# A change to a kernel

A Trainium2 kernel in raw Bass for eight cores. Each change is traced through the code before it is run; then its result is given, and at the end why.

## The inputs

From the reference program:

~~~python
D_MODEL = 1024
BATCH = 1
SEQ = 1024
DEPTH = 1
CHUNK = 64
EPS = 1e-6
A_WIDTH = 512
CONV_WIDTH_A = 3
N_HEADS = 8
N_KV_HEADS = 2
HEAD_DIM = 64
WINDOW = 128
WINDOW_CHUNKS = WINDOW // CHUNK
SGU_LEN = 128
SGU_GROUPS = 4
SGU_WIDTH = 512
SGU_GROUP_DIM = SGU_WIDTH // SGU_GROUPS
N_BRANCH = 3
BRANCH_WIDTH = 512
D_FF = 2816
CONV_WIDTH_F = 3
SPLIT_SIZES = (A_WIDTH, A_WIDTH, A_WIDTH,
               N_HEADS * HEAD_DIM, N_KV_HEADS * HEAD_DIM, N_KV_HEADS * HEAD_DIM,
               SGU_WIDTH, SGU_WIDTH,
               N_BRANCH * D_MODEL)
D_IN = sum(SPLIT_SIZES)
SPLIT_POINTS = [int(c) for c in np.cumsum(SPLIT_SIZES)[:-1]]
kernel_name = 'hybrid_gated_conv_swa_sgu_convffn'
_drawn_inputs = setup_inputs
def setup_inputs(seed: int = 0) -> dict:
    key = jax.random.key(seed)
    ks = jax.random.split(key, 17)
    f32 = jnp.float32
    nrm = lambda k, shape, scale: jax.random.normal(k, shape, f32) * scale
    return {
        'x': nrm(ks[0], (BATCH, SEQ, D_MODEL), 1.0),
        'mix_norm_g': 1.0 + nrm(ks[1], (DEPTH, D_MODEL), 0.02),
        'w_in': nrm(ks[2], (DEPTH, D_MODEL, D_IN), D_MODEL ** -0.5),
        'b_in': nrm(ks[3], (DEPTH, D_IN), 0.02),
        'conv_a_w': nrm(ks[4], (DEPTH, CONV_WIDTH_A, A_WIDTH), CONV_WIDTH_A ** -0.5),
        'q_norm_g': 1.0 + nrm(ks[5], (DEPTH, HEAD_DIM), 0.02),
        'k_norm_g': 1.0 + nrm(ks[6], (DEPTH, HEAD_DIM), 0.02),
        'attn_sink': nrm(ks[7], (DEPTH, N_HEADS), 0.5),
        'sgu_norm_g': 1.0 + nrm(ks[8], (DEPTH, SGU_WIDTH), 0.02),
        'sgu_w': nrm(ks[9], (DEPTH, SGU_GROUPS, SGU_LEN, SGU_LEN), SGU_LEN ** -0.5),
        'sgu_b': 1.0 + nrm(ks[10], (DEPTH, SGU_GROUPS, SGU_LEN), 0.02),
        'w_branch': nrm(ks[11], (DEPTH, N_BRANCH, BRANCH_WIDTH, D_MODEL), BRANCH_WIDTH ** -0.5),
        'w_out': nrm(ks[12], (DEPTH, D_MODEL, D_MODEL), D_MODEL ** -0.5),
        'ffn_norm_g': 1.0 + nrm(ks[13], (DEPTH, D_MODEL), 0.02),
        'w_up': nrm(ks[14], (DEPTH, D_MODEL, 2 * D_FF), D_MODEL ** -0.5),
        'conv_f_w': nrm(ks[15], (DEPTH, CONV_WIDTH_F, 2 * D_FF), CONV_WIDTH_F ** -0.5),
        'w_down': nrm(ks[16], (DEPTH, D_FF, D_MODEL), D_FF ** -0.5),
    }
def setup_inputs(seed=0):
    import zlib
    import numpy as np
    out = dict(_drawn_inputs(seed))
    spreads = {}
    factors = {'q_norm_g': 8.0,
     'k_norm_g': 8.0,
     'attn_sink': 8.0,
     'sgu_norm_g': 8.0,
     'sgu_b': 8.0,
     'ffn_norm_g': 4.257}
    for name, (base, spread) in spreads.items():
        noise = np.random.default_rng([zlib.crc32(name.encode()), seed]).standard_normal(out[name].shape)
        drawn = base * np.exp(spread * noise) if base else spread * noise
        out[name] = __import__('jax').numpy.asarray(drawn.astype(out[name].dtype))
    for name, factor in factors.items():
        out[name] = (out[name] * factor).astype(out[name].dtype)
    return out
~~~

## The kernel

This version passes the check below.

~~~python
from contextlib import ExitStack
import concourse.bass as bass
from concourse import mybir
F32 = mybir.dt.float32
F32R = mybir.dt.float32r
ALU = mybir.AluOpType
ACT = mybir.ActivationFunctionType
AX_X = mybir.AxisListType.X
CORES = 8
P = 128
SEQ = 1024
D = 1024
KD = D // P
BR = 512
KB = BR // P
OWN = SEQ // CORES
FRAME = 2 * OWN
HALO = 2
W = HALO + OWN
WA = 2 * HALO + OWN
T2 = FRAME - W
HD = 64
CHUNK = 64
SG = 4
SVV = BR + P
FF_TILES = 22
EPS = 1e-6
TILES = 10
BLOCK = KD * P
RING = 8
SPLIT = 3
DOWN_LAG = 2
C_MIX, C_FFN, C_BIAS = 0, 8, 16
N_BIAS = 45
C_CONVF = C_BIAS + N_BIAS
C_CONVA = C_CONVF + 2 * FF_TILES * 3
C_QG = C_CONVA + KB * 3
C_KG, C_SGU, C_SINK, C_MASK = C_QG + 1, C_QG + 2, C_QG + 6, C_QG + 16
C_HEADS = C_QG + 17
C_IDENT = C_HEADS + P
N_CONST = C_IDENT + P
Z_K, Z_Q, Z_U, Z_A, Z_GA, Z_GC, Z_GB, Z_OUT, Z_UP = 0, 1, 5, 9, 21, 37, 53, 69, 77
Z_END = Z_UP + 2 * FF_TILES
BIAS_OF = {Z_K: 0, Z_Q: 1, Z_U: 5, Z_GC: 9, Z_A: 17, Z_GA: 29, Z_GB: 37}
ACT_READS = list(range(Z_U, Z_A)) + list(range(Z_A, Z_GA, 3)) + list(range(Z_GA, Z_OUT, 2))
DVE_READS = [z for z in range(Z_END) if z not in ACT_READS]
DOWN_UNITS = FF_TILES // 2
SVV_UNITS = 3
STREAM = [("kq", i) for i in range(3)] + [("u", i) for i in range(2)] + [("a", i) for i in range(6)]
STREAM += [("svv", i) for i in range(SVV_UNITS)]
for _stage in ("ga", "gc", "gb"):
    STREAM += [(_stage, i) for i in range(KD)]
STREAM += [("out", i) for i in range(KD // 2)]
for _r in range(FF_TILES):
    STREAM += [("up", _r)]
    if _r % 2 == 0:
        STREAM += [("down", _r // 2)]
POOL_SPLITS = [0]
UNIT = {name: n for n, name in enumerate(STREAM)}
def unit_of(z):
    for z0, stage in ((Z_UP, "up"), (Z_OUT, "out"), (Z_GB, "gb"), (Z_GC, "gc"), (Z_GA, "ga"), (Z_A, "a"), (Z_U, "u"),
                      (Z_K, "kq")):
        if z >= z0:
            return UNIT[stage, (z - z0) // 2], (z - z0) % 2 * BLOCK
LAST_Z = {unit_of(z)[0]: z for z in range(Z_END)}
class Count:
    def __init__(self):
        self.n = 0
    def up(self):
        self.n += 1
        return self.n
def hybrid_layer(nc, x, w_kq, w_svv, w_u, w_gc, w_a, w_ga, w_gb, w_out, w_up, w_down, const, rows, sgu_wt,
                 alibi, out):
    with ExitStack() as ctx:
        def sb(name, shape, dt=F32):
            return ctx.enter_context(nc.sbuf_tensor(name, shape, dt))
        def sem(name):
            return ctx.enter_context(nc.semaphore(name))
        ring = sb("ring", [P, RING, 2 * BLOCK])
        split_hi = sb("split_hi", [P, SPLIT * 2 * BLOCK], F32R)
        split_lo = sb("split_lo", [P, SPLIT * 2 * BLOCK], F32R)
        const_sb = sb("const_sb", [P, N_CONST])
        rows_sb = sb("rows_sb", [P, SVV + SG * W])
        sgu_wt_sb = sb("sgu_wt_sb", [P, SG, P])
        ones = sb("ones", [P, P])
        eps = sb("eps", [P, 1])
        power = sb("power", [P, 1])
        xt = sb("xt", [P, KD, FRAME])
        rms_x = sb("rms_x", [P, FRAME])
        rs_x = sb("rs_x", [P, FRAME])
        h = sb("h", [P, KD, FRAME])
        k_own = sb("k_own", [P, 2, FRAME])
        q_main = sb("q_main", [P, 2, 4, CHUNK])
        q_halo = sb("q_halo", [P, P])
        q_scale = sb("q_scale", [P, 1])
        sv = sb("sv", [P, 2, SVV])
        sumsq = sb("sumsq", [P, 2])
        meansq = sb("meansq", [P, 2])
        rs_sv = sb("rs_sv", [P, 2])
        v_mid = sb("v_mid", [P, P])
        u = sb("u", [P, SG, W])
        sgu = sb("sgu", [P, SG, W])
        y_c = sb("y_c", [P, KB, W])
        peak = sb("peak", [P, TILES])
        sink_e = sb("sink_e", [P, TILES])
        denom = sb("denom", [P, TILES])
        y_b = sb("y_b", [P, KB, W])
        y_a = sb("y_a", [P, KB, W])
        merged = sb("merged", [P, KD, W])
        x1 = sb("x1", [P, KD, W])
        rms_x1 = sb("rms_x1", [P, W])
        rs_x1 = sb("rs_x1", [P, W])
        parts_hi = sb("parts_hi", [P, FF_TILES * OWN], F32R)
        parts_lo = sb("parts_lo", [P, FF_TILES * OWN], F32R)
        h_hi = parts_hi[:, 0:KD * FRAME].rearrange("p (k t) -> p k t", k=KD)
        h_lo = parts_lo[:, 0:KD * FRAME].rearrange("p (k t) -> p k t", k=KD)
        act_hi = parts_hi[:, :].rearrange("p (k t) -> p k t", k=FF_TILES)
        act_lo = parts_lo[:, :].rearrange("p (k t) -> p k t", k=FF_TILES)
        probs = sb("probs", [P, TILES * P])
        x1_sq = h[:, :, 0:W]
        xg = ring[:, RING - 1, :].rearrange("p (k t) -> p k t", k=KD)
        a_c, a_ch = (t[:, :, :].rearrange("p k t -> p (k t)")[:, 0:KB * WA].rearrange("p (j t) -> p j t", j=KB)
                     for t in (merged, x1))
        scratch = sb("scratch", [P, 4 * FRAME + 4 * 4 * W])
        place = [0]
        def short(n):
            place[0] += n
            assert place[0] <= scratch.shape[1]
            return scratch[:, place[0] - n:place[0]]
        x_sq = short(KD * FRAME).rearrange("p (k t) -> p k t", k=KD)
        place[0] = 0
        k_raw, k_sq, rms_k, rs_k = (short(FRAME) for _ in range(4))
        q_raw, q_sq, rms_q, rs_q = (short(4 * W) for _ in range(4))
        place[0] = 0
        probs_t = short(TILES * P)
        gate = short(4 * W).rearrange("p (j t) -> p j t", j=4)
        prod = short(2 * W).rearrange("p (j t) -> p j t", j=2)
        place[0] = 0
        x1_g = short(KD * W).rearrange("p (k t) -> p k t", k=KD)
        x1_rows = short(D)
        up_g, up_v = (short(2 * W).rearrange("p (s t) -> p s t", s=2) for _ in range(2))
        conv_g, conv_v = (short(2 * OWN).rearrange("p (s t) -> p s t", s=2) for _ in range(2))
        psum = ctx.enter_context(nc.psum_tensor("psum", [P, 8, 512], F32))
        def bank(n, width):
            return psum[:, n, 0:width]
        def banks(first, width):
            n = (width + 511) // 512
            return psum[:, first:first + n, :].rearrange("p a b -> p (a b)")[:, 0:width]
        def col(c):
            return const_sb[:, c:c + 1]
        def bias(z0, i):
            return col(C_BIAS + BIAS_OF[z0] + i)
        ident = const_sb[:, C_IDENT:C_IDENT + P]
        head_ones = const_sb[:, C_HEADS:C_HEADS + P]
        unit_in = [sem(f"unit_in{n}") for n in range(RING)]
        x_in = [sem(f"x_in{n}") for n in range(4)]
        const_in = sem("const_in")
        rows_in = sem("rows_in")
        sgu_wt_in = sem("sgu_wt_in")
        alibi_in = sem("alibi_in")
        k_in = sem("k_in")
        heads_in = sem("heads_in")
        out_done = sem("out_done")
        made = sem("made")
        masked = sem("masked")
        x_squared = sem("x_squared")
        x_gained = sem("x_gained")
        x_added = sem("x_added")
        x_summed = sem("x_summed")
        x_rooted = sem("x_rooted")
        x_scale = sem("x_scale")
        h_ready = sem("h_ready")
        h_split = sem("h_split")
        split_hi_done = sem("split_hi_done")
        split_done = sem("split_done")
        pool_split = sem("pool_split")
        z_done = sem("z_done")
        act_read = sem("act_read")
        dve_read = sem("dve_read")
        qk_biased = sem("qk_biased")
        qk_squared = sem("qk_squared")
        qk_summed = sem("qk_summed")
        qk_rooted = sem("qk_rooted")
        k_ready = sem("k_ready")
        q_ready = sem("q_ready")
        sv_done = sem("sv_done")
        sv_biased = sem("sv_biased")
        sv_gelu = sem("sv_gelu")
        sv_squared = sem("sv_squared")
        sv_mean = sem("sv_mean")
        sv_scale = sem("sv_scale")
        sv_ready = sem("sv_ready")
        v_ready = sem("v_ready")
        mixed = sem("mixed")
        mix_read = sem("mix_read")
        y_c_ready = sem("y_c_ready")
        scored = sem("scored")
        scores_read = sem("scores_read")
        shifted = sem("shifted")
        exps = sem("exps")
        probs_ready = sem("probs_ready")
        probs_turned = sem("probs_turned")
        probs_t_ready = sem("probs_t_ready")
        attended = sem("attended")
        y_b_ready = sem("y_b_ready")
        merge_add = sem("merge_add")
        x1_squared = sem("x1_squared")
        x1_added = sem("x1_added")
        x1_summed = sem("x1_summed")
        x1_rooted = sem("x1_rooted")
        x1_gained = sem("x1_gained")
        x1_turned = sem("x1_turned")
        x1_rows_ready = sem("x1_rows_ready")
        conv_done = sem("conv_done")
        silu_done = sem("silu_done")
        act_done = sem("act_done")
        act_hi_done = sem("act_hi_done")
        act_lo_done = sem("act_lo_done")
        down_used = sem("down_used")
        down_done = sem("down_done")
        out_ready = sem("out_ready")
        dve_step = sem("dve_step")
        def read_of(z):
            return (act_read, ACT_READS.index(z) + 1) if z in ACT_READS else (dve_read, DVE_READS.index(z) + 1)
        def split_index(n):
            stage, i = STREAM[n]
            return i if stage == "svv" else SVV_UNITS + i
        def loaded(n):
            return unit_in[n % RING], 16 * (n // RING + 1)
        def split_wait(i):
            if i in POOL_SPLITS:
                return pool_split, POOL_SPLITS.index(i) + 1
            return split_done, i + 1 - sum(p < i for p in POOL_SPLITS)
        def freed(n):
            return split_wait(split_index(n)) if STREAM[n][0] in ("svv", "down") else (z_done, LAST_Z[n] + 1)
        def unit_width(n):
            return KD * SVV - 2 * 2 * BLOCK if STREAM[n] == ("svv", 2) else 2 * BLOCK
        def split_slot(n):
            first = split_index(n) % SPLIT * 2 * BLOCK
            return slice(first, first + unit_width(n))
        block = ctx.enter_context(nc.Block())
        @block.sync
        def _(sp):
            pairs = {"kq": w_kq, "u": w_u, "a": w_a, "out": w_out, "up": w_up, "down": w_down}
            gated = {"gc": w_gc, "ga": w_ga, "gb": w_gb}
            def load(n):
                stage, i = STREAM[n]
                if n >= RING:
                    sp.wait_ge(*freed(n - RING))
                if n == RING - 1:
                    sp.wait_ge(z_done, Z_U)
                    sp.wait_ge(h_ready, KD)
                slot = ring[:, n % RING, :]
                if (stage, i) == ("kq", 2):
                    dst, src = slot[:, 0:BLOCK], w_kq[4]
                elif stage == "svv":
                    dst, src = slot[:, 0:unit_width(n)], w_svv[:, i * 2 * BLOCK:i * 2 * BLOCK + unit_width(n)]
                elif stage in gated:
                    dst, src = slot[:, 0:BLOCK + BR], gated[stage][i]
                else:
                    dst = slot.rearrange("p (b n) -> p b n", b=2)
                    src = pairs[stage][2 * i:2 * i + 2].rearrange("b p n -> p b n")
                sp.dma_start(dst, src).then_inc(unit_in[n % RING], 16)
            def load_x(n):
                sp.dma_start(xt[:, 2 * n:2 * n + 2, :], x[:, 2 * n:2 * n + 2, :]).then_inc(x_in[n], 16)
            load_x(0)
            sp.dma_start(const_sb[:, 0:C_HEADS], const[:, 0:C_HEADS]).then_inc(const_in, 16)
            sp.dma_start(ring[:, 0, 0:BLOCK], w_kq[0]).then_inc(k_in, 16)
            for n in range(1, 4):
                load_x(n)
            sp.dma_start(ring[:, 0, BLOCK:2 * BLOCK], w_kq[1]).then_inc(unit_in[0], 16)
            load(1)
            sp.dma_start(const_sb[:, C_HEADS:N_CONST], const[:, C_HEADS:N_CONST]).then_inc(heads_in, 16)
            for n in range(2, len(STREAM)):
                load(n)
                if STREAM[n] == ("svv", SVV_UNITS - 1):
                    sp.dma_start(rows_sb[:, :], rows.to_broadcast([P, SVV + SG * W])).then_inc(rows_in, 16)
                    sp.dma_start(sgu_wt_sb[:, :, :], sgu_wt).then_inc(sgu_wt_in, 16)
                if STREAM[n] == ("ga", 1):
                    sp.dma_start(probs[:, :], alibi).then_inc(alibi_in, 16)
            for half in range(2):
                cols = slice(half * 512, (half + 1) * 512)
                sp.wait_ge(out_ready, half + 1)
                sp.dma_start(out[:, cols], x1_rows[:, cols]).then_inc(out_done, 16)
            sp.wait_ge(out_done, 32)
        @block.gpsimd
        def _(pool):
            pool.memset(ones[:, :], 1.0).then_inc(made, 1)
            pool.memset(eps[:, :], EPS).then_inc(made, 1)
            pool.memset(power[:, :], -0.5).then_inc(made, 1)
            pool.memset(q_halo[:, :], 0.0).then_inc(made, 1)
            pool.wait_ge(made, 4)
            pool.memset(k_own[HD:P, 0, :], 0.0).then_inc(made, 1)
            pool.wait_ge(made, 5)
            pool.memset(k_own[0:HD, 1, :], 0.0).then_inc(made, 1)
            pool.wait_ge(made, 6)
            def split_unit(n):
                part = split_slot(n)
                pool.wait_ge(split_hi_done, split_index(n) + 1)
                pool.tensor_tensor(split_lo[:, part], ring[:, n % RING, :], split_hi[:, part].bitcast(F32),
                                   ALU.subtract).then_inc(pool_split, 1)
                pool.wait_ge(*split_wait(split_index(n)))
            split_unit(UNIT["svv", 0])
            pool.wait_ge(sgu_wt_in, 16)
            pool.memset(sgu_wt_sb[CHUNK:P, :, 0:CHUNK], 0.0).then_inc(masked, 1)
            pool.wait_ge(masked, 1)
            for grp in range(2):
                pool.wait_ge(sv_squared, grp + 1)
                pool.tensor_scalar(meansq[:, grp:grp + 1], sumsq[:, grp:grp + 1], 1.0 / BR, EPS,
                                   ALU.mult, ALU.add).then_inc(sv_mean, 1)
                pool.wait_ge(sv_mean, grp + 1)
                pool.tensor_tensor(rs_sv[:, grp:grp + 1], meansq[:, grp:grp + 1], power[:, :],
                                   ALU.pow).then_inc(sv_scale, 1)
            pool.wait_ge(sv_biased, 4)
            pool.wait_ge(sv_scale, 2)
            pool.tensor_copy(v_mid[0:HD, :], sv[0:HD, 1, BR:SVV]).then_inc(v_ready, 1)
            pool.wait_ge(v_ready, 1)
            pool.tensor_copy(v_mid[HD:P, :], sv[HD:P, 0, BR:SVV]).then_inc(v_ready, 1)
            pool.wait_ge(v_ready, 2)
            for i in range(1, KD):
                pool.wait_ge(x1_squared, i + 1)
                pool.tensor_tensor(x1_sq[:, 0, :], x1_sq[:, 0, :], x1_sq[:, i, :], ALU.add).then_inc(x1_added, 1)
                pool.wait_ge(x1_added, i)
        @block.scalar
        def _(act):
            def split_unit(n):
                stage, i = STREAM[n]
                act.wait_ge(*loaded(n))
                if stage == "down" and i >= SPLIT:
                    act.wait_ge(down_used, 2 * (i - SPLIT + 1))
                elif stage == "down":
                    act.wait_ge(sv_done, 4)
                act.activation(split_hi[:, split_slot(n)], ring[:, n % RING, 0:unit_width(n)],
                               ACT.Copy).then_inc(split_hi_done, 1)
            def read(z, dst, func, c, width=W):
                act.wait_ge(z_done, z + 1)
                act.activation(dst, bank(z % 4, width), func, bias=col(C_BIAS + c)).then_inc(act_read, 1)
            for n in range(4):
                act.wait_ge(x_in[n], 16)
                act.activation(x_sq[:, 2 * n:2 * n + 2, :], xt[:, 2 * n:2 * n + 2, :], ACT.Square).then_inc(x_squared, 1)
            act.wait_ge(made, 2)
            act.wait_ge(x_summed, 1)
            act.activation(rms_x[:, :], bank(5, FRAME), ACT.Sqrt, bias=eps[:, :], scale=1.0 / D).then_inc(x_rooted, 1)
            act.wait_ge(const_in, 16)
            def add_bias(z, rows_of, squares_of):
                act.wait_ge(*read_of(z))
                act.activation(squares_of, rows_of, ACT.Square, bias=col(C_BIAS + z)).then_inc(qk_squared, 1)
                act.activation(rows_of, rows_of, ACT.Identity, bias=col(C_BIAS + z)).then_inc(qk_biased, 1)
            add_bias(Z_K, k_raw, k_sq)
            act.wait_ge(h_ready, KD)
            act.activation(h_hi, h[:, :, :], ACT.Copy).then_inc(h_split, 1)
            for j in range(4):
                add_bias(Z_Q + j, q_raw[:, j * W:(j + 1) * W], q_sq[:, j * W:(j + 1) * W])
            act.wait_ge(qk_summed, 1)
            act.activation(rms_k, bank(4, FRAME), ACT.Sqrt, bias=eps[:, :], scale=1.0 / HD).then_inc(qk_rooted, 1)
            for g in range(SG):
                read(Z_U + g, u[:, g, :], ACT.Gelu_apprx_tanh, BIAS_OF[Z_U] + g)
            for j in range(KB):
                read(Z_A + 3 * j, a_c[:, j, :], ACT.Identity, BIAS_OF[Z_A] + 3 * j, WA)
                if j == 0:
                    act.wait_ge(qk_summed, 2)
                    act.activation(rms_q.rearrange("p (a b) -> p a b", a=2), psum[:, 6:8, 0:2 * W], ACT.Sqrt,
                                   bias=eps[:, :], scale=1.0 / HD).then_inc(qk_rooted, 1)
                if j == KB - 2:
                    for i in range(SVV_UNITS):
                        split_unit(UNIT["svv", i])
            for grp in range(2):
                rows_v = sv[:, grp, 0:BR]
                act.wait_ge(sv_biased, 2 * grp + 2)
                act.activation(rows_v, rows_v, ACT.Gelu_apprx_tanh).then_inc(sv_gelu, 1)
                act.wait_ge(sv_gelu, grp + 1)
                unused_squares = (y_c, y_b)[grp][:, :, :].rearrange("p j t -> p (j t)")[:, 0:BR]
                act.activation(unused_squares, rows_v, ACT.Square, accum_out=sumsq[:, grp:grp + 1]).then_inc(sv_squared, 1)
            act.wait_ge(q_ready, 8)
            def sigmoid(z0, i, done):
                n = done + i
                if n >= 4:
                    z_before = (Z_GA, Z_GC, Z_GB)[(n - 4) // KD] + 2 * ((n - 4) % KD) + 1
                    act.wait_ge(*read_of(z_before))
                read(z0 + 2 * i, gate[:, n % 4, :], ACT.Sigmoid, BIAS_OF[z0] + i)
            for i in range(KD):
                sigmoid(Z_GA, i, 0)
                if i == 5:
                    act.wait_ge(shifted, 2)
                    act.activation(probs[:, :], probs[:, :], ACT.Exp).then_inc(exps, 1)
                    act.activation(sink_e[:, :], sink_e[:, :], ACT.Exp).then_inc(exps, 1)
            for i in range(KD):
                sigmoid(Z_GC, i, KD)
                if i == 2:
                    act.wait_ge(probs_turned, 1)
                    act.activation(probs_t, banks(4, TILES * P), ACT.Copy).then_inc(probs_t_ready, 1)
            for i in range(KD):
                sigmoid(Z_GB, i, 2 * KD)
            for i in range(KD):
                act.wait_ge(*read_of(Z_OUT + i))
                act.activation(x1_sq[:, i, :], x1[:, i, :], ACT.Square).then_inc(x1_squared, 1)
            act.wait_ge(x1_summed, 1)
            act.activation(rms_x1[:, :], bank(4, W), ACT.Sqrt, bias=eps[:, :], scale=1.0 / D).then_inc(x1_rooted, 1)
            act.wait_ge(x1_turned, 1)
            act.activation(x1_rows[:, :], banks(6, D), ACT.Copy).then_inc(x1_rows_ready, 1)
            split_unit(UNIT["down", 0])
            for r in range(FF_TILES):
                act.wait_ge(conv_done, 2 * r + 1)
                act.activation(conv_g[:, r % 2, :], conv_g[:, r % 2, :], ACT.Silu).then_inc(silu_done, 1)
                act.wait_ge(act_done, r + 1)
                act.activation(act_hi[:, r, :], conv_v[:, r % 2, :], ACT.Copy).then_inc(act_hi_done, 1)
                if r % 2 and r < FF_TILES - 1:
                    split_unit(UNIT["down", (r + 1) // 2])
        @block.vector
        def _(dve):
            n = Count()
            def stepped(instruction):
                instruction.then_inc(dve_step, 1)
                dve.wait_ge(dve_step, n.up())
            def split_unit(m):
                part = split_slot(m)
                dve.wait_ge(split_hi_done, split_index(m) + 1)
                dve.tensor_tensor(split_lo[:, part], ring[:, m % RING, 0:unit_width(m)], split_hi[:, part].bitcast(F32),
                                  ALU.subtract).then_inc(split_done, 1)
            dve.wait_ge(const_in, 16)
            adds = 0
            for c in range(4):
                dve.wait_ge(x_in[c], 16)
                for k in range(2 * c, 2 * c + 2):
                    dve.tensor_scalar(xg[:, k, :], xt[:, k, :], col(C_MIX + k), None, ALU.mult).then_inc(x_gained, 1)
                dve.wait_ge(x_squared, c + 1)
                for k in range(max(2 * c, 1), 2 * c + 2):
                    if adds:
                        dve.wait_ge(x_added, adds)
                    dve.tensor_tensor(x_sq[:, 0, :], x_sq[:, 0, :], x_sq[:, k, :], ALU.add).then_inc(x_added, 1)
                    adds += 1
            dve.tensor_scalar(q_scale[:, :], col(C_QG), HD ** -0.5, None, ALU.mult).then_inc(dve_step, 1)
            n.up()
            dve.wait_ge(x_rooted, 1)
            dve.reciprocal(rs_x[:, :], rms_x[:, :]).then_inc(x_scale, 1)
            dve.wait_ge(x_scale, 1)
            def scale_product(z, dst, width=W):
                dve.wait_ge(z_done, z + 1)
                dve.tensor_tensor(dst, bank(z % 4, width), rs_x[:, FRAME - width:FRAME], ALU.mult).then_inc(dve_read, 1)
            scale_product(Z_K, k_raw, FRAME)
            scale_product(Z_Q, q_raw[:, 0:W])
            dve.wait_ge(x_gained, KD)
            for k in range(KD):
                dve.tensor_tensor(h[:, k, :], xg[:, k, :], rs_x[:, :], ALU.mult).then_inc(h_ready, 1)
            for j in range(1, 4):
                scale_product(Z_Q + j, q_raw[:, j * W:(j + 1) * W])
            dve.wait_ge(h_split, 1)
            dve.wait_ge(h_ready, KD)
            dve.tensor_tensor(h_lo, h[:, :, :], h_hi.bitcast(F32), ALU.subtract).then_inc(h_split, 1)
            dve.wait_ge(qk_rooted, 1)
            stepped(dve.reciprocal(rs_k, rms_k))
            dve.wait_ge(made, 6)
            dve.wait_ge(qk_biased, 1)
            for g in range(2):
                half = slice(g * HD, (g + 1) * HD)
                dve.scalar_tensor_tensor(out=k_own[half, g, :], in0=k_raw[half, :], scalar=const_sb[half, C_KG:C_KG + 1],
                                         in1=rs_k[half, :], op0=ALU.mult, op1=ALU.mult).then_inc(k_ready, 1)
            def norm_q(j):
                dve.wait_ge(qk_rooted, 2)
                dve.wait_ge(qk_biased, 5)
                every = slice(j * W, (j + 1) * W)
                main, halo = slice(j * W + HALO, (j + 1) * W), slice(j * W, j * W + HALO)
                stepped(dve.reciprocal(rs_q[:, every], rms_q[:, every]))
                dve.scalar_tensor_tensor(out=q_main[:, :, j, :], in0=q_raw[:, main].rearrange("p (c t) -> p c t", t=CHUNK),
                                         scalar=q_scale[:, :], in1=rs_q[:, main].rearrange("p (c t) -> p c t", t=CHUNK),
                                         op0=ALU.mult, op1=ALU.mult).then_inc(q_ready, 1)
                dve.scalar_tensor_tensor(out=q_halo[:, j * HALO:(j + 1) * HALO], in0=q_raw[:, halo], scalar=q_scale[:, :],
                                         in1=rs_q[:, halo], op0=ALU.mult, op1=ALU.mult).then_inc(q_ready, 1)
            def taps(dst, src, width, w0, done):
                stepped(dve.tensor_scalar(dst, src[:, 2:2 + width], col(w0 + 2), None, ALU.mult))
                stepped(dve.scalar_tensor_tensor(out=dst, in0=src[:, 1:1 + width], scalar=col(w0 + 1), in1=dst,
                                                 op0=ALU.mult, op1=ALU.add))
                dve.scalar_tensor_tensor(out=dst, in0=src[:, 0:width], scalar=col(w0), in1=dst,
                                         op0=ALU.mult, op1=ALU.add).then_inc(done, 1)
            def branch_a(j):
                z = Z_A + 3 * j
                dve.wait_ge(*read_of(z))
                dve.wait_ge(z_done, z + 2)
                dve.scalar_tensor_tensor(out=a_ch[:, j, :], in0=bank((z + 1) % 4, WA), scalar=bias(Z_A, 3 * j + 1),
                                         in1=a_c[:, j, :], op0=ALU.add, op1=ALU.mult).then_inc(dve_read, 1)
                dve.wait_ge(*read_of(z + 1))
                stepped(dve.tensor_scalar(a_ch[:, j, 0:2 * HALO], a_ch[:, j, 0:2 * HALO], col(C_MASK), None, ALU.mult))
                taps(y_a[:, j, :], a_ch[:, j, :], W, C_CONVA + 3 * j, dve_step)
                dve.wait_ge(dve_step, n.up())
                dve.wait_ge(z_done, z + 3)
                dve.scalar_tensor_tensor(out=y_a[:, j, :], in0=bank((z + 2) % 4, W), scalar=bias(Z_A, 3 * j + 2),
                                         in1=y_a[:, j, :], op0=ALU.add, op1=ALU.mult).then_inc(dve_read, 1)
            for j in range(KB):
                branch_a(j)
                if j in (1, 2):
                    norm_q(j - 1)
                if j == KB - 2:
                    split_unit(UNIT["svv", 1])
                    split_unit(UNIT["svv", 2])
            norm_q(2)
            norm_q(3)
            dve.wait_ge(rows_in, 16)
            for grp in range(2):
                for half in range(2):
                    cols = slice(half * SVV // 2, (half + 1) * SVV // 2)
                    dve.wait_ge(sv_done, 2 * grp + half + 1)
                    dve.tensor_tensor(sv[:, grp, cols], bank(4 + 2 * grp + half, SVV // 2), rows_sb[:, cols],
                                      ALU.add).then_inc(sv_biased, 1)
            tiles = probs[:, :].rearrange("p (a b) -> p a b", b=P)
            sink = const_sb[:, C_SINK:C_SINK + TILES]
            def scale_sv():
                for grp in range(2):
                    dve.wait_ge(sv_scale, grp + 1)
                    dve.wait_ge(sv_squared, grp + 1)
                    dve.tensor_scalar(sv[:, grp, 0:BR], sv[:, grp, 0:BR], rs_sv[:, grp:grp + 1], None,
                                      ALU.mult).then_inc(sv_ready, 1)
            def branch_c():
                for g in range(SG):
                    dve.wait_ge(mixed, 2 * (g // 2) + 2)
                    dve.scalar_tensor_tensor(out=sgu[:, g, :], in0=psum[:, 6 + g // 2, g % 2 * W:(g % 2 + 1) * W],
                                             scalar=col(C_SGU + g), in1=rows_sb[:, SVV + g * W:SVV + (g + 1) * W],
                                             op0=ALU.mult, op1=ALU.add).then_inc(mix_read, 1)
                    dve.wait_ge(mix_read, g + 1)
                    dve.wait_ge(*read_of(Z_U + g))
                    dve.tensor_tensor(y_c[:, g, :], sgu[:, g, :], u[:, g, :], ALU.mult).then_inc(y_c_ready, 1)
            def shift_scores():
                dve.wait_ge(alibi_in, 16)
                dve.wait_ge(scored, 1)
                dve.tensor_tensor(probs[:, :], banks(4, TILES * P), probs[:, :], ALU.add).then_inc(scores_read, 1)
                dve.wait_ge(scores_read, 1)
                stepped(dve.tensor_reduce(peak[:, :], tiles, AX_X, ALU.max))
                stepped(dve.tensor_tensor(peak[:, :], peak[:, :], sink, ALU.max))
                dve.tensor_tensor(tiles, tiles, peak[:, :].unsqueeze(2).to_broadcast([P, TILES, P]),
                                  ALU.subtract).then_inc(shifted, 1)
                dve.tensor_tensor(sink_e[:, :], sink, peak[:, :], ALU.subtract).then_inc(shifted, 1)
            def scale_probs():
                dve.wait_ge(exps, 2)
                stepped(dve.tensor_reduce(denom[:, :], tiles, AX_X, ALU.add))
                stepped(dve.tensor_tensor(denom[:, :], denom[:, :], sink_e[:, :], ALU.add))
                stepped(dve.reciprocal(denom[:, :], denom[:, :]))
                dve.tensor_tensor(tiles, tiles, denom[:, :].unsqueeze(2).to_broadcast([P, TILES, P]),
                                  ALU.mult).then_inc(probs_ready, 1)
            def attention_out():
                dve.wait_ge(attended, 1)
                for g in range(2):
                    half = slice(g * HD, (g + 1) * HD)
                    for c in range(2):
                        dve.tensor_copy(y_b[half, :, HALO + c * CHUNK:HALO + (c + 1) * CHUNK],
                                        psum[half, 7 - 3 * c, g * 256:(g + 1) * 256].rearrange("p (j t) -> p j t", t=CHUNK)
                                        ).then_inc(y_b_ready, 1)
                    dve.tensor_copy(y_b[half, :, 0:HALO],
                                    psum[half, 5, g * 4 * HALO:(g + 1) * 4 * HALO].rearrange("p (j t) -> p j t", t=HALO)
                                    ).then_inc(y_b_ready, 1)
            def merge(z0, i, done):
                m = done + i
                z = z0 + 2 * i + 1
                dve.wait_ge(*read_of(z - 1))
                dve.wait_ge(z_done, z + 1)
                if not done:
                    dve.tensor_tensor(merged[:, i, :], bank(z % 4, W), gate[:, m % 4, :], ALU.mult).then_inc(dve_read, 1)
                    return
                if m >= KD + 2:
                    dve.wait_ge(merge_add, m - KD - 1)
                dve.tensor_tensor(prod[:, m % 2, :], bank(z % 4, W), gate[:, m % 4, :], ALU.mult).then_inc(dve_read, 1)
                dve.wait_ge(*read_of(z))
                if done == 2 * KD:
                    dve.wait_ge(merge_add, i + 1)
                dve.tensor_tensor(merged[:, i, :], merged[:, i, :], prod[:, m % 2, :], ALU.add).then_inc(merge_add, 1)
            scale_sv()
            for i in range(KD):
                merge(Z_GA, i, 0)
                if i == 2:
                    branch_c()
                if i == 4:
                    shift_scores()
                if i == 6:
                    scale_probs()
            dve.wait_ge(*read_of(Z_GA + 2 * KD - 1))
            for i in range(KD):
                merge(Z_GC, i, KD)
                if i == 5:
                    attention_out()
            for i in range(KD):
                merge(Z_GB, i, 2 * KD)
            for i in range(KD):
                z = Z_OUT + i
                dve.wait_ge(z_done, z + 1)
                dve.tensor_tensor(x1[:, i, :], bank(z % 4, W), xt[:, i, T2:FRAME], ALU.add).then_inc(dve_read, 1)
                dve.wait_ge(*read_of(z))
                dve.tensor_scalar(x1_g[:, i, :], x1[:, i, :], col(C_FFN + i), None, ALU.mult).then_inc(x1_gained, 1)
            dve.wait_ge(x1_rooted, 1)
            stepped(dve.reciprocal(rs_x1[:, :], rms_x1[:, :]))
            stepped(dve.tensor_scalar(rs_x1[:, 0:HALO], rs_x1[:, 0:HALO], col(C_MASK), None, ALU.mult))
            for r in range(FF_TILES):
                s = r % 2
                z = Z_UP + 2 * r
                for i, (up, conv) in enumerate(((up_g, conv_g), (up_v, conv_v))):
                    dve.wait_ge(z_done, z + i + 1)
                    dve.tensor_tensor(up[:, s, :], bank((z + i) % 4, W), rs_x1[:, :], ALU.mult).then_inc(dve_read, 1)
                    dve.wait_ge(*read_of(z + i))
                    if r >= 2 and i == 0:
                        dve.wait_ge(act_lo_done, r - 1)
                    taps(conv[:, s, :], up[:, s, :], OWN, C_CONVF + 6 * r + 3 * i, conv_done)
                if r % 2 == 0:
                    split_unit(UNIT["down", r // 2])
                dve.wait_ge(conv_done, 2 * r + 2)
                dve.wait_ge(silu_done, r + 1)
                dve.tensor_tensor(conv_v[:, s, :], conv_v[:, s, :], conv_g[:, s, :], ALU.mult).then_inc(act_done, 1)
                dve.wait_ge(act_hi_done, r + 1)
                dve.tensor_tensor(act_lo[:, r, :], conv_v[:, s, :], act_hi[:, r, :].bitcast(F32),
                                  ALU.subtract).then_inc(act_lo_done, 1)
            dve.wait_ge(x1_rows_ready, 1)
            for half in range(2):
                cols = slice(half * 512, (half + 1) * 512)
                dve.wait_ge(down_done, half + 1)
                dve.tensor_tensor(x1_rows[:, cols], bank(4 + half, 512), x1_rows[:, cols], ALU.add).then_inc(out_ready, 1)
        @block.tensor
        def _(pe):
            def product(z, moving, width=W, tiles=KD, first=0, ready=None):
                n, at = unit_of(z)
                pe.wait_ge(*((k_in, 16) if z == Z_K else loaded(n)))
                if z >= 4:
                    pe.wait_ge(*read_of(z - 4))
                for k in range(tiles):
                    if ready:
                        pe.wait_ge(*ready(k))
                    mm = pe.matmul(bank(z % 4, width), ring[:, n % RING, at + k * P:at + (k + 1) * P],
                                   moving[:, k, first:first + width], start=k == 0, stop=k == tiles - 1)
                mm.then_inc(z_done, 1)
            def from_h(z, width=W):
                product(z, h, width, first=FRAME - width, ready=lambda k: (h_ready, k + 1))
            def from_xg(z, width=W):
                product(z, xg, width, first=FRAME - width, ready=lambda k: (x_gained, k + 1))
            def sums(dst, of, squares):
                return pe.matmul(dst, of, squares, start=True, stop=True)
            from_xg(Z_K, FRAME)
            pe.wait_ge(made, 1)
            pe.wait_ge(x_added, KD - 1)
            sums(bank(5, FRAME), ones[:, :], x_sq[:, 0, :]).then_inc(x_summed, 1)
            for j in range(4):
                from_xg(Z_Q + j)
            pe.wait_ge(heads_in, 16)
            pe.wait_ge(qk_squared, 1)
            sums(bank(4, FRAME), head_ones, k_sq).then_inc(qk_summed, 1)
            for g in range(SG):
                from_h(Z_U + g)
            pe.wait_ge(qk_squared, 5)
            sums(bank(6, 2 * W), head_ones, q_sq[:, 0:2 * W])
            sums(bank(7, 2 * W), head_ones, q_sq[:, 2 * W:4 * W]).then_inc(qk_summed, 1)
            def conv_products(j):
                from_h(Z_A + 3 * j, WA)
                from_h(Z_A + 3 * j + 1, WA)
                from_h(Z_A + 3 * j + 2)
            for j in range(KB):
                conv_products(j)
            pe.wait_ge(h_split, 2)
            pe.wait_ge(qk_rooted, 2)
            for grp in range(2):
                tokens = slice(grp * OWN, (grp + 1) * OWN)
                for half in range(2):
                    for k in range(KD):
                        cols = slice(k * SVV + half * SVV // 2, k * SVV + (half + 1) * SVV // 2)
                        pe.wait_ge(*split_wait(0))
                        if cols.stop > 2 * BLOCK:
                            pe.wait_ge(*split_wait(1))
                        if cols.stop > 4 * BLOCK:
                            pe.wait_ge(*split_wait(2))
                        for part, (a, w) in enumerate(((h_hi, split_hi), (h_hi, split_lo), (h_lo, split_hi))):
                            mm = pe.matmul(bank(4 + 2 * grp + half, SVV // 2), a[:, k, tokens], w[:, cols],
                                           start=k == 0 and part == 0, stop=k == KD - 1 and part == 2)
                    mm.then_inc(sv_done, 1)
            def mix():
                pe.wait_ge(sv_ready, 2)
                pe.wait_ge(sv_biased, 4)
                pe.wait_ge(masked, 1)
                for g in range(SG):
                    cols = slice(g * P, (g + 1) * P)
                    first = g % 2 * W
                    pe.matmul(psum[:, 6 + g // 2, first:first + HALO], sv[:, 0, cols], sgu_wt_sb[:, g, P - HALO:P],
                              start=True, stop=True)
                    pe.matmul(psum[:, 6 + g // 2, first + HALO:first + W], sv[:, 1, cols], sgu_wt_sb[:, g, :],
                              start=True, stop=True).then_inc(mixed, 1)
            def score():
                pe.wait_ge(q_ready, 8)
                pe.wait_ge(k_ready, 2)
                pe.wait_ge(qk_rooted, 2)
                pe.wait_ge(mix_read, 2)
                for c in range(2):
                    window = ((OWN, CHUNK), (CHUNK, CHUNK)) if c == 0 else ((OWN, P),)
                    for g in range(2):
                        for pair in range(2):
                            at = (2 * g + pair) * P
                            for first, width in window:
                                pe.matmul(psum[:, 4 + c, at:at + width],
                                          q_main[:, c, 2 * pair:2 * pair + 2, :].rearrange("p j t -> p (j t)"),
                                          k_own[:, g, first:first + width], start=True, stop=True)
                                at += width
                for g in range(2):
                    mm = pe.matmul(psum[:, 6, g * P:(g + 1) * P], q_halo[:, :], k_own[:, g, 0:P], start=True, stop=True)
                mm.then_inc(scored, 1)
            def turn_probs():
                pe.wait_ge(probs_ready, 1)
                for t in range(TILES):
                    cols = slice(t * P, (t + 1) * P)
                    mm = pe.transpose(banks(4, TILES * P)[:, cols], probs[:, cols], ident)
                mm.then_inc(probs_turned, 1)
            def attend():
                pe.wait_ge(probs_t_ready, 1)
                pe.wait_ge(v_ready, 2)
                pe.wait_ge(mix_read, SG)
                pe.matmul(bank(7, 512), v_mid[:, :], probs_t[:, 0:512], start=True, stop=True)
                pe.matmul(bank(4, 512), sv[:, 1, BR:SVV], probs_t[:, 512:1024], start=True, stop=True)
                for g in range(2):
                    first = 1024 + g * P
                    mm = pe.matmul(psum[:, 5, g * 4 * HALO:(g + 1) * 4 * HALO], sv[:, 0, BR:SVV],
                                   probs_t[:, first:first + 4 * HALO], start=True, stop=True)
                mm.then_inc(attended, 1)
            for i in range(KD):
                from_h(Z_GA + 2 * i)
                product(Z_GA + 2 * i + 1, y_a, tiles=KB, ready=lambda k: read_of(Z_A + 3 * k + 2))
                if i == 1:
                    mix()
                if i == 3:
                    score()
            for i in range(KD):
                from_h(Z_GC + 2 * i)
                product(Z_GC + 2 * i + 1, y_c, tiles=KB, ready=lambda k: (y_c_ready, k + 1))
                if i == 1:
                    turn_probs()
                if i == 4:
                    attend()
            pe.wait_ge(y_b_ready, 6)
            for i in range(KD):
                from_h(Z_GB + 2 * i)
                product(Z_GB + 2 * i + 1, y_b, tiles=KB)
            for i in range(KD):
                product(Z_OUT + i, merged, ready=lambda k: (merge_add, KD + k + 1))
            for i in range(KD):
                pe.wait_ge(*read_of(Z_OUT + i))
                mm = pe.transpose(banks(6, D)[:, i * P:(i + 1) * P], x1[:, i, HALO:W], ident)
            mm.then_inc(x1_turned, 1)
            def down(r):
                d = r // 2
                pe.wait_ge(*split_wait(SVV_UNITS + d))
                pe.wait_ge(act_lo_done, r + 1)
                for half in range(2):
                    first = d % SPLIT * 2 * BLOCK + r % 2 * D + half * 512
                    cols = slice(first, first + 512)
                    for part, (a, w) in enumerate(((act_hi, split_hi), (act_hi, split_lo), (act_lo, split_hi))):
                        mm = pe.matmul(bank(4 + half, 512), a[:, r, :], w[:, cols], start=r == 0 and part == 0,
                                       stop=r == FF_TILES - 1 and part == 2)
                    if r == FF_TILES - 1:
                        mm.then_inc(down_done, 1)
                if r < FF_TILES - 1:
                    mm.then_inc(down_used, 1)
            for r in range(FF_TILES):
                for z in (Z_UP + 2 * r, Z_UP + 2 * r + 1):
                    product(z, x1_g, ready=lambda k: (x1_gained, k + 1))
                    if z == Z_UP:
                        pe.wait_ge(x1_added, KD - 1)
                        sums(bank(4, W), ones[:, :], x1_sq[:, 0, :]).then_inc(x1_summed, 1)
                if r == DOWN_LAG:
                    pe.wait_ge(x1_rooted, 1)
                if r >= DOWN_LAG:
                    down(r - DOWN_LAG)
            for r in range(FF_TILES - DOWN_LAG, FF_TILES):
                down(r)
def blocks(w, cols):
    import numpy as np
    k = w.shape[0] // P
    w = w[:, cols].reshape(k, P, len(cols) // P, P)
    return np.ascontiguousarray(w.transpose(2, 1, 0, 3)).reshape(len(cols) // P, P, k * P)
def build(nc, shapes):
    args = [nc.dram_tensor(k, s, F32, kind="ExternalInput").ap() for k, s in shapes]
    out = nc.dram_tensor("out", (OWN, D), F32, kind="ExternalOutput").ap()
    hybrid_layer(nc, *args, out)
def kernel(**inputs):
    import concourse.bacc as bacc
    import numpy as np
    from concourse.bass_utils import run_bass_kernel_spmd
    a = {k: np.asarray(v) for k, v in inputs.items()}
    f = np.float32
    ab, ac, ah, qo, ko, vo, uo, so, go = 0, 512, 1024, 1536, 2048, 2176, 2304, 2816, 3328
    tile = np.arange(P)
    half = np.arange(HD)
    every = np.arange(D)
    q_cols = np.concatenate([np.concatenate([qo + j * HD + half, qo + (4 + j) * HD + half]) for j in range(4)])
    u_cols = uo + np.arange(BR)
    a_cols = np.concatenate([np.concatenate([ac + j * P + tile, ah + j * P + tile, ab + j * P + tile]) for j in range(KB)])
    gate_cols = {n: go + n * D + every for n in range(3)}
    heads = q_cols - qo
    w_in, b_in, wb = a["w_in"][0], a["b_in"][0], a["w_branch"][0]
    ff = np.concatenate([np.concatenate([r * P + tile, FF_TILES * P + r * P + tile]) for r in range(FF_TILES)])
    def gated(n, rows):
        return np.concatenate([blocks(w_in, gate_cols[n]), blocks(wb[n][rows], every)], axis=2)
    svv_cols = np.concatenate([so + np.arange(BR), vo + tile])
    bias_cols = np.concatenate([ko + tile, q_cols, u_cols, gate_cols[2], a_cols, gate_cols[0], gate_cols[1]])
    row = np.arange(P)
    sink = np.zeros((P, TILES), f)
    slope = np.zeros((P, TILES), f)
    for t in range(8):
        head = 4 * (t // 2 % 2) + 2 * (t % 2) + row // CHUNK
        sink[:, t] = a["attn_sink"][0][head]
        slope[:, t] = 2.0 ** -(head + 1.0)
    rows_halo = np.arange(4 * HALO)
    for g in range(2):
        head = 4 * g + rows_halo // HALO
        sink[rows_halo, 8 + g] = a["attn_sink"][0][head]
        slope[rows_halo, 8 + g] = 2.0 ** -(head + 1.0)
    query = np.zeros((P, TILES), int)
    key = np.zeros((TILES, P), int)
    for t in range(8):
        query[:, t] = OWN + t // 4 * CHUNK + row % CHUNK
        key[t] = np.concatenate([OWN + half, CHUNK + half]) if t < 4 else OWN + row
    query[rows_halo, 8:] = (OWN - HALO + rows_halo % HALO)[:, None]
    key[8:] = row
    dist = (-slope[:, :, None] * np.abs(query[:, :, None] - key[None])).astype(f)
    heads_of = (row[:, None] // HD == row[None, :] // HD).astype(f)
    conv_f = a["conv_f_w"][0][:, ff].reshape(3, 2 * FF_TILES, P).transpose(2, 1, 0).reshape(P, -1)
    conv_a = a["conv_a_w"][0].reshape(3, KB, P).transpose(2, 1, 0).reshape(P, -1)
    sgu_b = a["sgu_b"][0]
    shared = {
        "w_kq": blocks(w_in, np.concatenate([ko + tile, q_cols])),
        "w_svv": w_in[:, svv_cols].reshape(KD, P, SVV).transpose(1, 0, 2).reshape(P, KD * SVV),
        "w_u": blocks(w_in, u_cols),
        "w_gc": gated(2, np.arange(BR)),
        "w_a": blocks(w_in, a_cols),
        "w_ga": gated(0, np.arange(BR)),
        "w_gb": gated(1, heads),
        "w_out": blocks(a["w_out"][0], every),
        "w_up": blocks(a["w_up"][0], ff),
        "w_down": a["w_down"][0].reshape(FF_TILES, P, D),
    }
    rows = np.concatenate([b_in[svv_cols], np.concatenate([sgu_b[:, P - HALO:], sgu_b], axis=1).reshape(-1)])[None, :]
    sgu_wt = a["sgu_w"][0].transpose(2, 0, 1)
    padded = np.concatenate([np.zeros((OWN, D), f), a["x"][0]])
    in_maps = []
    shared = {k: np.ascontiguousarray(v) for k, v in shared.items()}
    rows, sgu_wt = np.ascontiguousarray(rows), np.ascontiguousarray(sgu_wt)
    for core in range(CORES):
        frame = padded[core * OWN:core * OWN + FRAME]
        const = np.concatenate([
            a["mix_norm_g"][0].reshape(KD, P).T, a["ffn_norm_g"][0].reshape(KD, P).T, b_in[bias_cols].reshape(-1, P).T,
            conv_f, conv_a, np.tile(a["q_norm_g"][0], 2)[:, None], np.tile(a["k_norm_g"][0], 2)[:, None],
            a["sgu_norm_g"][0].reshape(SG, P).T, sink, np.full((P, 1), float(core > 0), f), heads_of, np.eye(P, dtype=f),
        ], axis=1)
        alibi = dist.copy()
        if core == 0:
            alibi[np.broadcast_to(key[None] < OWN, alibi.shape)] = -1e30
        in_maps.append({
            "x": np.ascontiguousarray(frame.reshape(FRAME, KD, P).transpose(2, 1, 0)), **shared,
            "const": np.ascontiguousarray(const), "rows": rows, "sgu_wt": sgu_wt,
            "alibi": np.ascontiguousarray(alibi.reshape(P, TILES * P)),
        })
    in_maps = [{f"in_{k}": v for k, v in m.items()} for m in in_maps]
    nc = bacc.Bacc("TRN2", target_bir_lowering=False, num_devices=1)
    build(nc, [(k, v.shape) for k, v in in_maps[0].items()])
    r = run_bass_kernel_spmd(nc, in_maps, core_ids=list(range(CORES)))
    return np.concatenate([r.results[c]["out"] for c in range(CORES)])[None]
~~~

## The check

Each version is built for the chip and then run in the instruction-level simulator with its race detector on. The run must end, and the outputs must be finite and agree with the reference within bounds. A version can fail by a data race, a semaphore race, a deadlock, NaN or inf, wrong values, a read of memory that it has not written, or a refusal by the build. The simulator fills memory that was never written with NaN and refuses most reads of bytes that still belong to an earlier tile. The race detector takes semaphore waits and drains, with what follows from them, as order. Queue order serves between TensorE's matmuls and transposes, except in the row-tile case below; on another engine it does not order a compute instruction's write after an earlier compute instruction's read, whatever the distance. It also counts as data races, when nothing orders them, two engines on one PSUM bank and 32-partition quadrant, reads included; two matmuls from different row tiles of one tiling mode into one bank and quadrant; and two Pool instructions in which different Q7 cores both read or both write the same 16 partitions, the cores being counted from each operand's start partition. A wait on an engine's compute instruction covers its earlier compute instructions. Most reads of SBUF or PSUM bytes last written under another tensor's name are refused, padding included.

## Change 1, to the kernel above

~~~diff
--- before.py
+++ after.py
@@ -29,7 +29,7 @@
 BLOCK = KD * P
 RING = 8
 SPLIT = 3
-DOWN_LAG = 2
+DOWN_LAG = 3
 C_MIX, C_FFN, C_BIAS = 0, 8, 16
 N_BIAS = 45
 C_CONVF = C_BIAS + N_BIAS
@@ -734,20 +734,19 @@
                 pe.wait_ge(*read_of(Z_OUT + i))
                 mm = pe.transpose(banks(6, D)[:, i * P:(i + 1) * P], x1[:, i, HALO:W], ident)
             mm.then_inc(x1_turned, 1)
-            def down(r):
+            def down_half(r, half):
                 d = r // 2
                 pe.wait_ge(*split_wait(SVV_UNITS + d))
                 pe.wait_ge(act_lo_done, r + 1)
-                for half in range(2):
-                    first = d % SPLIT * 2 * BLOCK + r % 2 * D + half * 512
-                    cols = slice(first, first + 512)
-                    for part, (a, w) in enumerate(((act_hi, split_hi), (act_hi, split_lo), (act_lo, split_hi))):
-                        mm = pe.matmul(bank(4 + half, 512), a[:, r, :], w[:, cols], start=r == 0 and part == 0,
-                                       stop=r == FF_TILES - 1 and part == 2)
-                    if r == FF_TILES - 1:
-                        mm.then_inc(down_done, 1)
-                if r < FF_TILES - 1:
-                    mm.then_inc(down_used, 1)
+                first = d % SPLIT * 2 * BLOCK + r % 2 * D + half * 512
+                cols = slice(first, first + 512)
+                for part, (a, w) in enumerate(((act_hi, split_hi), (act_hi, split_lo), (act_lo, split_hi))):
+                    mm = pe.matmul(bank(4 + half, 512), a[:, r, :], w[:, cols], start=r == 0 and part == 0,
+                                   stop=r == FF_TILES - 1 and part == 2)
+                return mm
+            def down(r):
+                down_half(r, 0)
+                down_half(r, 1).then_inc(down_used, 1)
             for r in range(FF_TILES):
                 for z in (Z_UP + 2 * r, Z_UP + 2 * r + 1):
                     product(z, x1_g, ready=lambda k: (x1_gained, k + 1))
@@ -758,8 +757,11 @@
                     pe.wait_ge(x1_rooted, 1)
                 if r >= DOWN_LAG:
                     down(r - DOWN_LAG)
-            for r in range(FF_TILES - DOWN_LAG, FF_TILES):
+            for r in range(FF_TILES - DOWN_LAG, FF_TILES - 2):
                 down(r)
+            for half in range(2):
+                down_half(FF_TILES - 2, half)
+                down_half(FF_TILES - 1, half).then_inc(down_done, 1)
 def blocks(w, cols):
     import numpy as np
     k = w.shape[0] // P
~~~

### Trace

1. The diff, hunk by hunk.
 - `DOWN_LAG = 3` (was 2): it shifts which `down` follows each up pair on TensorE, the place of `pe.wait_ge(x1_rooted, 1)`, and the tail range.
 - `down` is cut into `down_half(r, half)` plus a wrapper. It touches banks 4 and 5, `split_hi`, `split_lo`, `act_hi`, `act_lo`, the waits on `split_done` and `act_lo_done`, and the increments of `down_used` and `down_done`.
 - The tail runs `down` over `range(FF_TILES - DOWN_LAG, FF_TILES - 2)`, then per half the rows 20 and 21, with `down_done` on row 21.

2. Coverage of rows. In the main loop `if r >= DOWN_LAG: down(r - DOWN_LAG)` gives rows 0 to 18 for r = 3 to 21. The tail range is `range(19, 20)`, so row 19. Then half 0 takes rows 20 and 21, and half 1 takes rows 20 and 21. Each half of each of the 22 rows is issued once, with three matmuls each.

3. Accumulation flags. `start=r == 0 and part == 0` fires once per bank, at row 0. `stop` fires at row 21, part 2. Does the new order at the tail mix the groups? Half 0 goes to `bank(4, 512)` and half 1 to `bank(5, 512)`. The Trainium skill's PSUM page limits what a `first_mm` clears to the one 2 KiB bank that it writes, so row 0 of half 1 does not clear the bits of bank 4. The up products use banks 0 to 3 by `z % 4`. Nothing else writes banks 4 or 5 after row 0 provided that the sum in bank 4 comes first, which step 4 takes.

4. The sum in bank 4. `sums(bank(4, W), ones[:, :], x1_sq[:, 0, :])` is issued after product `Z_UP` (r = 0), and ScalarE reads it for `rms_x1`, signalling `x1_rooted`. The first writer of bank 4 afterwards is `down(0)`. Now it is issued at r = 3, and `if r == DOWN_LAG: pe.wait_ge(x1_rooted, 1)` stands just before it in the same trip. Did anything at r = 2 lean on the old wait? At r = 2 TensorE issues products 81 and 82 into banks 1 and 2, guarded by `read_of(z - 4)`. Those reads by VectorE multiply by `rs_x1`, which is made after `x1_rooted`. Nothing else needs the old place. Bank 5 was last read by `attention_out`, signalled by `y_b_ready` and waited for by TensorE at 6 before the GB stage. The transposes into banks 6 and 7 are not touched by `down`.

5. Counts of `down_used`. Previously rows 0 to 20 incremented it; now rows 0 to 19 do, through `down_half(r, 1).then_inc(down_used, 1)`, ending at 20. The waiter is ScalarE: `act.wait_ge(down_used, 2 * (i - SPLIT + 1))` for i = 3 to 10, with values 2, 4, ..., 16. The largest, 16, is reached by row 15. The two increments missing against 22 rows have no waiter.

6. Is the slot really free at each value? Unit i uses slot `(3 + i) % 3 = i % 3`, and `down_half` reads `d % SPLIT * 2 * BLOCK`, the same slot. Unit 3 overwrites unit 0, whose rows are 0 and 1; value 2 means that row 1, half 1 has completed. Unit 7 overwrites unit 4 (rows 8, 9) and waits for 10. Unit 10 overwrites unit 7 (rows 14, 15) and waits for 16. The increment is on the last of the six matmuls of a row, and matmuls complete in program order by the Trainium skill's TensorE page, so half 0 is covered too. VectorE writes `split_lo` after `split_hi_done`, which follows the ScalarE wait, so its overwrite is ordered as well. The tail reorders only rows 20 and 21 of unit 10, slot 1, which no later unit overwrites.

7. Could the longer lag close a cycle? The ScalarE loop at odd r splits unit (r + 1)/2, waiting for `down_used` of r - 3, thus for row r - 4. That row is issued by TensorE in trip r - 1.
 - First such trip: r = 5, unit 3, value 2, row 1, issued in trip 4 after products 85 and 86. Row 1 needs `act_lo_done` 2 and the split of unit 0, which VectorE makes in its trip 0. Products 85 and 86 need the VectorE reads of 81 and 82, its trip 2.
 - Middle: r = 11, unit 6, value 8, row 7, issued in trip 10; it needs `act_lo_done` 8 and unit 3, split in VectorE trip 6, whose ScalarE half came in trip 5.
 - Last: r = 19, unit 10, value 16, row 15, issued in trip 18; it needs `act_lo_done` 16 and unit 7, made in VectorE trip 14.
 VectorE trip r is reached from up products of trip r, and every dependence of TensorE in trip r points to VectorE trips r - 3 or r - 2. With lag 3 ScalarE still asks for a row issued before up trip r. A lag of 5 or more would have asked for a later one. No cycle closes here.

8. The ring. A down unit's slot is freed by `split_wait`, independent of the row matmuls. Relative to up 0 at index 0, down d is at 3d + 1. Its slot is taken by index 3d + 9, which is up 2d + 6. The split of unit d occurs in VectorE trip 2d, whose prerequisites are up trip 2d and, through ScalarE, row 2d - 5 in TensorE trip 2d - 2. All precede up 2d + 6. The slot of down e, 3e + 1 - 8, belongs to up 2e - 5 and is freed by `z_done`. The loads do not stall for good.

9. The waits in the tail. Row 20 waits `split_wait(13)`: index 13 + 1 minus one Pool split is `split_done` 13. VectorE makes two svv splits and eleven down splits, 13 in all. `act_lo_done` 21 and 22 are both reached by VectorE before it waits for `down_done`. The second half repeats satisfied waits. VectorE's last loop waits on nothing from rows 20 and 21 before `act_lo_done` 22.

10. `down_done` and the final read. Is bank 4 complete when its count is 1? Increment 1 is on row 21, half 0, part 2, after rows 0 to 20 of half 0, all issued earlier. VectorE then reads `bank(4, 512)` while TensorE writes bank 5 for rows 20 and 21. The banks differ, so no bank conflict arises, and no further TensorE write to bank 4 exists. Count 2 is on row 21, half 1. The increments come from one engine in order, so each wait has one meaning. `x1_rows` is guarded by `x1_rows_ready` and then by `out_ready` per half, as its columns are disjoint.

11. Activation storage. `act_hi` and `act_lo` have one slice per r, so the longer lag overwrites nothing. `conv_v[:, s, :]` is reused after `act_lo_done` r - 1 and is never read by TensorE. Values: per bank the addends and their order (row, then part) are the same, so the sums are unchanged.

12. Weighing. The riskiest new access is the VectorE read of bank 4 at `down_done` 1 while TensorE still works on row 20 of half 1; `return mm` from `down_half(FF_TILES - 1, 0)` with `.then_inc(down_done, 1)` places the count on the last bank 4 write, and the rest goes to bank 5. The slot reuse with the longer lag is closed by `act.wait_ge(down_used, 2 * (i - SPLIT + 1))`. No race, cycle or missing row was found; the forecast is a pass.

Verdict before the run: it passes the check (chance of passing: 96 in 100).

### Result

The version passed the check. It also gave the right result on a Trainium2 chip.

## Why change 1 passed

A near version failed with a data race:

~~~text
PsumBankConflict: PSUM bank conflict (core 0): DVE READ(psum) and the earlier PE WRITE(psum) both use PSUM bank 4, partitions 0-31, and nothing orders them: the earlier instruction is PE instruction #1149 and engine DVE is only synchronized with PE instructions through #1146.
Prior Instruction I-3792 :  PE Matmult out=[dt.float32@psum_set+2304:[[4096, 128], [1, 256]]] in=[dt.float32r@split_hi_set+3328:[[6144, 128], [1, 256]], dt.float32r@parts_lo_set+2688:[[2816, 128], [1, 128]]] start_tensor_calc=False stop_tensor_calc=True tile_size=(128, 128) tile_position=(0, 0)  update:S[down_done]++1
[cut]
~~~

From that version to this one (the hunks that bear on the fault; 2 others are left out):

~~~diff
--- before.py
+++ after.py
@@ -607,8 +606,8 @@
                                   ALU.subtract).then_inc(act_lo_done, 1)
             dve.wait_ge(x1_rows_ready, 1)
-            for i in range(D // LAST_COLS):
-                cols = slice(i * LAST_COLS, (i + 1) * LAST_COLS)
-                dve.wait_ge(down_done, i + 1)
-                dve.tensor_tensor(x1_rows[:, cols], banks(4, D)[:, cols], x1_rows[:, cols], ALU.add).then_inc(out_ready, 1)
+            for half in range(2):
+                cols = slice(half * 512, (half + 1) * 512)
+                dve.wait_ge(down_done, half + 1)
+                dve.tensor_tensor(x1_rows[:, cols], bank(4 + half, 512), x1_rows[:, cols], ALU.add).then_inc(out_ready, 1)
         @block.tensor
         def _(pe):
@@ -736,19 +735,17 @@
                 mm = pe.transpose(banks(6, D)[:, i * P:(i + 1) * P], x1[:, i, HALO:W], ident)
             mm.then_inc(x1_turned, 1)
-            def down(r):
+            def down_half(r, half):
                 d = r // 2
                 pe.wait_ge(*split_wait(SVV_UNITS + d))
                 pe.wait_ge(act_lo_done, r + 1)
-                width = 512 if r < FF_TILES - 1 else LAST_COLS
-                for at in range(0, D, width):
-                    first = d % SPLIT * 2 * BLOCK + r % 2 * D + at
-                    cols = slice(first, first + width)
-                    for part, (a, w) in enumerate(((act_hi, split_hi), (act_hi, split_lo), (act_lo, split_hi))):
-                        mm = pe.matmul(banks(4, D)[:, at:at + width], a[:, r, :], w[:, cols], start=r == 0 and part == 0,
-                                       stop=r == FF_TILES - 1 and part == 2 and (at + width) % 512 == 0)
-                    if r == FF_TILES - 1:
-                        mm.then_inc(down_done, 1)
-                if r < FF_TILES - 1:
-                    mm.then_inc(down_used, 1)
+                first = d % SPLIT * 2 * BLOCK + r % 2 * D + half * 512
+                cols = slice(first, first + 512)
+                for part, (a, w) in enumerate(((act_hi, split_hi), (act_hi, split_lo), (act_lo, split_hi))):
+                    mm = pe.matmul(bank(4 + half, 512), a[:, r, :], w[:, cols], start=r == 0 and part == 0,
+                                   stop=r == FF_TILES - 1 and part == 2)
+                return mm
+            def down(r):
+                down_half(r, 0)
+                down_half(r, 1).then_inc(down_used, 1)
             for r in range(FF_TILES):
                 for z in (Z_UP + 2 * r, Z_UP + 2 * r + 1):
@@ -761,6 +758,9 @@
                 if r >= DOWN_LAG:
                     down(r - DOWN_LAG)
-            for r in range(FF_TILES - DOWN_LAG, FF_TILES):
+            for r in range(FF_TILES - DOWN_LAG, FF_TILES - 2):
                 down(r)
+            for half in range(2):
+                down_half(FF_TILES - 2, half)
+                down_half(FF_TILES - 1, half).then_inc(down_done, 1)
 def blocks(w, cols):
     import numpy as np
~~~

The easiest place to break is the early read at the end. VectorE starts `bank(4 + half, 512)` after `down_done` 1, while TensorE still has six matmuls queued.

The checker's stated rule counts two engines on one PSUM bank and 32-partition quadrant as a race when nothing orders them, disjoint columns included. The Trainium skill's PSUM page says the same of the chip. So the first count must follow the last write to bank 4.

Here it does. `down_half(FF_TILES - 2, half)` and `down_half(FF_TILES - 1, half).then_inc(down_done, 1)` finish rows 20 and 21 of half 0 first. Everything later goes to bank 5, and matmuls complete in order.

The near version counted each 256-column quarter of row 21. Its message names a Matmult at `psum_set+2304`, which is 4 × 512 + 256, the second quarter of row 21, in bank 4. VectorE was synchronized only through #1146, three matmuls before #1149. That fits the first quarter's `down_done`, so nothing kept VectorE's read of bank 4 from overlapping the writes of the second quarter. Separate columns gave no protection.

The rest holds too. `down_used` now ends at 20, and its largest wait is 16, reached by row 15. `pe.wait_ge(x1_rooted, 1)` moves with `DOWN_LAG` and still precedes `down(0)`, the next writer of bank 4.

The trace in hindsight. The forecast was right. Step 10 decided it: no write to bank 4 follows the first `down_done`. Steps 5 to 7 rightly closed slot reuse and the lag.

Step 7 is false in "every dependence of TensorE in trip r points to VectorE trips r - 3 or r - 2". When r - 3 is odd, the split of its unit was made in trip r - 4. The step's own example shows it: TensorE trip 10 needs unit 3, split in VectorE trip 6. That dependence is older still, so the absence of a cycle stands.

The pass confirms the tail order, the longer lag and the count of 20 on `down_used`. The chip result agrees for this version.

To carry over. When an accumulation's last steps are reordered so that another engine can read early, check that each count follows the last write to the whole PSUM bank and quadrant it releases, not merely to the columns read.
